# A change to a kernel

A Trainium2 kernel in Tile. Each change is traced through the code before it is run; then its result is given, and at the end why.

## The inputs

From the reference program:

~~~python
D_MODEL = 1024
BATCH = 1
SEQ = 1024
DEPTH = 2
GRID_W = 64
CTX_LEN = 256
EPS = 1e-6
ROPE_BASE = 10000.0
CONV_CH = 256
CONV_K = 31
RET_HEADS = 4
RET_DK = 64
RET_DV = 64
RET_CHUNK = 64
MLA_HEADS = 8
MLA_Q_RANK = 256
MLA_KV_RANK = 128
MLA_NOPE = 64
MLA_ROPE = 32
MLA_V = 64
D_MIX = CONV_CH + RET_HEADS * RET_DV + MLA_HEADS * MLA_V
PROJ_SIZES = (2 * CONV_CH, RET_HEADS * RET_DK, RET_HEADS * RET_DK, RET_HEADS * RET_DV, RET_HEADS * RET_DV,
              MLA_Q_RANK, MLA_KV_RANK, MLA_ROPE)
D_IN = 2 * CONV_CH + 2 * RET_HEADS * RET_DK + 2 * RET_HEADS * RET_DV + MLA_Q_RANK + MLA_KV_RANK + MLA_ROPE
D_FF = ((8 * D_MODEL // 3 + 255) // 256) * 256
ATTN_BLOCK = 128
kernel_name = "hybrid_conv_retention_mla_dit_block"
_drawn_inputs = setup_inputs
def setup_inputs(seed: int = 0) -> dict:
    key = jax.random.key(seed)
    ks = iter(jax.random.split(key, 32))
    L = DEPTH
    def nrm(shape, scale):
        return jax.random.normal(next(ks), shape, jnp.float32) * scale
    def gain(n):
        return 1.0 + nrm((L, n), 0.02)
    base = jnp.log1p(-jnp.power(2.0, -5.0 - jnp.arange(RET_HEADS, dtype=jnp.float32)))
    return {
        "x": nrm((BATCH, SEQ, D_MODEL), 1.0),
        "c": nrm((BATCH, D_MODEL), 1.0),
        "ctx": nrm((BATCH, CTX_LEN, D_MODEL), 1.0),
        "c_ctx": nrm((D_MODEL,), 1.0),
        "mod_w": nrm((L, D_MODEL, 6 * D_MODEL), 0.5 * D_MODEL ** -0.5),
        "mod_b": nrm((L, 6 * D_MODEL), 0.02),
        "pre1_g": gain(D_MODEL),
        "post1_g": gain(D_MODEL),
        "pre2_g": gain(D_MODEL),
        "post2_g": gain(D_MODEL),
        "w_in": nrm((L, D_MODEL, D_IN), D_MODEL ** -0.5),
        "conv_w": nrm((L, CONV_K, CONV_CH), CONV_K ** -0.5),
        "conv_b": nrm((L, CONV_CH), 0.02),
        "conv_ln_g": gain(CONV_CH),
        "conv_ln_b": nrm((L, CONV_CH), 0.02),
        "ret_log_decay": base[None, None, :] * jnp.exp(nrm((L, 2, RET_HEADS), 0.1)),
        "ret_gn_g": gain(RET_HEADS * RET_DV),
        "mla_q_norm_g": gain(MLA_Q_RANK),
        "mla_w_uq": nrm((L, MLA_Q_RANK, MLA_HEADS * (MLA_NOPE + MLA_ROPE)), MLA_Q_RANK ** -0.5),
        "mla_kv_norm_g": gain(MLA_KV_RANK),
        "mla_w_ukv": nrm((L, MLA_KV_RANK, MLA_HEADS * (MLA_NOPE + MLA_V)), MLA_KV_RANK ** -0.5),
        "w_out": nrm((L, D_MIX, D_MODEL), D_MIX ** -0.5),
        "ffn_w_in": nrm((L, D_MODEL, 2 * D_FF), D_MODEL ** -0.5),
        "ffn_w_out": nrm((L, D_FF, D_MODEL), D_FF ** -0.5),
    }
def setup_inputs(seed=0):
    import zlib
    import numpy as np
    out = dict(_drawn_inputs(seed))
    spreads = {}
    factors = {'pre1_g': 4.381,
     'post1_g': 6.546,
     'pre2_g': 5.027,
     'post2_g': 6.865,
     'conv_b': 5.706,
     'conv_ln_g': 35.566,
     'conv_ln_b': 36.165,
     'ret_gn_g': 8.0,
     'mla_q_norm_g': 8.0,
     'mla_kv_norm_g': 8.0}
    for name, (base, spread) in spreads.items():
        noise = np.random.default_rng([zlib.crc32(name.encode()), seed]).standard_normal(out[name].shape)
        drawn = base * np.exp(spread * noise) if base else spread * noise
        out[name] = __import__('jax').numpy.asarray(drawn.astype(out[name].dtype))
    for name, factor in factors.items():
        out[name] = (out[name] * factor).astype(out[name].dtype)
    return out
~~~

## The kernel

This version passes the check below. Parts that the changes do not touch are left out, as marked.

~~~python
import math
from contextlib import ExitStack
import numpy as np
import concourse.bass as bass
import concourse.tile as tile
from concourse import mybir
from concourse.masks import make_identity
F32 = mybir.dt.float32
F32R = mybir.dt.float32r
BF16 = mybir.dt.bfloat16
AF = mybir.ActivationFunctionType
ALU = mybir.AluOpType
AX = mybir.AxisListType
PSUM = bass.MemoryType.PSUM
DRAM = bass.MemoryType.DRAM
D = 1024
T = 1024
TC = 256
L = 2
EPS = 1e-6
CH = 256
KW = 31
PADC = KW // 2
H_RET = 4
H_MLA = 8
NOPE = 64
ROPE = 32
DQ = NOPE + ROPE
FF = 2816
NJ = FF // 128
KT = D // 128
LAT = list(range(8))
CTX = [8, 9]
NTOK = T + TC
SCALE = DQ ** -0.5
NV = 89 + 48
def body(tc, I, out):
    nc = tc.nc
    mult, add, sub = ALU.mult, ALU.add, ALU.subtract
    def pool(name, bufs=1, space=None, side=None):
        kw = {}
        if space is not None:
            kw["space"] = space
        if side is not None:
            kw["side"] = side
        return tc.tile_pool(name=name, bufs=bufs, reuse_waits="tile", **kw)
# ... lines 47 to 52 left out
    drp = es.enter_context(tc.tile_pool(name="dram", bufs=1, space=DRAM))
    pst = [None]
    pools = {}
    def psum(**tags):
        if pst[0] is not None:
            pst[0].close()
        pst[0] = ExitStack()
        pools.clear()
        for tag, bufs in tags.items():
            pools[tag] = pst[0].enter_context(pool(f"ps_{tag}", bufs, PSUM))
    def bank(tag="mm", cols=512):
        return pools[tag].tile([128, cols], F32, name=tag, tag=tag)
    def tt(out, a, b, op, eng=None):
        (eng or nc.vector).tensor_tensor(out=out, in0=a, in1=b, op=op)
    def split(h, l, t, heng=None, leng=None):
        if heng is None:
            nc.scalar.copy(h, t)
        else:
            heng.tensor_copy(h, t)
        tt(l, t, h, sub, leng)
    def piece(src, n=1024, heng=None, leng=None):
        raw = rawp.tile([128, 1024], F32, name="raw", tag="raw")
        nc.sync.dma_start(out=raw[:, :n], in_=src)
        h = whp.tile([128, 1024], F32R, name="wh", tag="wh")
        l = wlp.tile([128, 1024], F32R, name="wl", tag="wl")
        split(h[:, :n], l[:, :n], raw[:, :n], heng, leng or nc.gpsimd)
        return h, l
    def mms(ps, xs, start=True, stop=True):
        for i, (a, b) in enumerate(xs):
            nc.tensor.matmul(ps, lhsT=a, rhs=b, start=start and i == 0, stop=stop and i == len(xs) - 1)
    class Ticks:
        def __init__(self):
            self.n, self.k, self.q = 0, 0, []
        def later(self, d, f, *a):
            self.q.append((self.n + d, self.k, f, a))
            self.k += 1
        def run(self, until):
            while True:
                due = sorted(x[:2] for x in self.q if x[0] <= until)
                if not due:
                    return
                i = next(i for i, x in enumerate(self.q) if x[:2] == due[0])
                _, _, f, a = self.q.pop(i)
                f(*a)
        def tick(self):
            self.n += 1
            self.run(self.n)
        def flush(self):
            while self.q:
                self.tick()
# ... lines 103 to 105 left out
    ident = cp.tile([128, 128], F32, name="ident")
    make_identity(nc, ident)
    cin = cp.tile([128, KT, 2], F32, name="cin")
    nc.sync.dma_start(out=cin, in_=I["cond"])
    vec = cp.tile([128, L, NV], F32, name="vec")
    O_PRE, O_CW, O_CB, O_LG, O_LB, O_GN, O_QN, O_KN, O_MB = (0, 8), 16, 78, 80, 82, 84, 86, 88, 89
    mh = cp.tile([128, 1], F32, name="mh")
    nc.vector.memset(mh, -0.5)
    ones = cp.tile([128, 2], F32, name="ones")
    nc.vector.memset(ones, 1.0)
    fold = cp.tile([5, 2], F32, name="fold")
    posd = cp.tile([128, 2, 128], F32, name="posd")
    posc = cp.tile([128, 4], F32, name="posc")
    cw = cp.tile([128, L, 2 * KW], F32, name="cw")
    cs = cp.tile([128, KT, 2], F32, name="cs")
# ... lines 121 to 123 left out
    cst = cp.tile([128, KT, 2, 2], F32R, name="cst")
# ... lines 125 to 127 left out
    def load_consts():
        nc.sync.dma_start(out=vec, in_=I["vecs"].rearrange("l p n -> p l n"))
        nc.sync.dma_start(out=fold, in_=I["fold"])
    def decay_tables():
# ... lines 132 to 134 left out
        for l in range(L):
            lg = cp.tile([128, 2, H_RET], F32, name=f"lg{l}")
            nc.sync.dma_start(out=lg, in_=I["decay"][l:l + 1, :].to_broadcast([128, 2 * H_RET]))
            d = cp.tile([128, H_RET, 128], F32, name=f"dT{l}")
# ... lines 139 to 143 left out
            x_ = cp.tile([128, 2, H_RET], F32, name=f"xi{l}")
            z_ = cp.tile([128, 2, H_RET], F32, name=f"zeta{l}")
            g_ = cp.tile([128, H_RET], F32, name=f"gC{l}")
# ... lines 147 to 151 left out
    def rstd_of(ss, n, w=1):
        v = smp.tile([128, 4], F32, name="rv", tag="rv")
        nc.vector.tensor_scalar(out=v[:, :w], in0=ss, scalar1=1.0 / n, scalar2=EPS, op0=mult, op1=add)
        r = smp.tile([128, 4], F32, name="rr", tag="rr")
        tt(r[:, :w], v[:, :w], mh.to_broadcast([128, w]), ALU.pow, nc.gpsimd)
        return r
    modA, modS, modG = {}, {}, {}
    def mod_mm(l, s, mp, rp, tag, leng):
        rows = mp.tile([5, 1024], F32, name="rows", tag="rows")
        nc.sync.dma_start(out=rows[4:5, :], in_=I["mod_b"][l, s:s + 1, :])
        ps = [bank(tag) for _ in range(2)]
        for k in range(KT):
            raw = rp.tile([128, 1024], F32, name="raw", tag="raw")
            nc.sync.dma_start(out=raw, in_=I["mod_w"][l, k * 128:k * 128 + 128, s * D:s * D + D])
            h = whp.tile([128, 1024], F32R, name="wh", tag="wh")
            w = wlp.tile([128, 1024], F32R, name="wl", tag="wl")
# ... lines 168 to 174 left out
        if s in (2, 5):
            g = mp.tile([2, 1024], F32, name="grow", tag="grow")
# ... lines 177 to 182 left out
            gd = [drp.tile([1, 1024], F32, name=f"gd{l}{s}{w}") for w in range(2)]
# ... lines 184 to 190 left out
        t = cp.tile([128, KT, 2], F32, name=f"mv{l}{s}")
# ... lines 192 to 201 left out
    def mod_vec(l, s, ws, mp, tag):
        accs = {w: mp.tile([128, 1024], F32, name=f"macc{w}", tag=f"macc{w}") for w in ws}
        for k in range(KT):
            raw = rawp.tile([128, 1024], F32, name="raw", tag="raw")
# ... lines 206 to 212 left out
        if s in (2, 5):
            gd = []
            for w in ws:
                g = mp.tile([1, 1024], F32, name="grow", tag="grow")
                b = mp.tile([1, 1024], F32, name="brow", tag="brow")
# ... lines 218 to 225 left out
                d = drp.tile([1, 1024], F32, name=f"gd{l}{s}{w}")
# ... lines 227 to 231 left out
        t = cp.tile([128, KT, 2], F32, name=f"mv{l}{s}")
# ... lines 233 to 246 left out
    class Feat:
        def __init__(self, p, tag):
            self.h, self.l = [], []
            for g, n in enumerate((512, 512, 256)):
                self.h.append(p.tile([128, KT, n], F32R, name=f"{tag}h{g}"))
                self.l.append(p.tile([128, KT, n], F32R, name=f"{tag}l{g}"))
        def tok(self, k, t):
            g, o = (t // 4, (t % 4) * 128)
            return self.h[g][:, k, o:o + 128], self.l[g][:, k, o:o + 128]
        def grp(self, k, g):
            return self.h[g][:, k, :], self.l[g][:, k, :]
    def rms_tile(x, xn, junk):
        ss = smp.tile([128, 2], F32, name="ss", tag="ss")
        for i in range(2):
            nc.scalar.activation(out=junk[i], in_=x[:, i * 512:i * 512 + 512], func=AF.Square, accum_out=ss[:, i:i + 1])
        s1 = smp.tile([128, 1], F32, name="s1", tag="s1")
        tt(s1, ss[:, 0:1], ss[:, 1:2], add)
        r = rstd_of(s1, D)
        for i in range(2):
            nc.vector.tensor_scalar_mul(xn[i], x[:, i * 512:i * 512 + 512], r[:, :1])
    def modulate_pair(feat, tp, xns, tiles, A, S, tag, raw=None):
        w = 1 if tiles[0] >= 8 else 0
        g, o = tiles[0] // 4, (tiles[0] % 4) * 128
        for k0 in range(0, KT, 2):
# ... lines 271 to 280 left out
            t = tp.tile([128, 2, 256], F32, name="ht", tag="ht")
# ... lines 282 to 286 left out
    for t in LAT:
        xcur[t] = I["x"][0, t * 128:t * 128 + 128, :]
    for t in CTX:
        xcur[t] = I["ctx"][0, (t - 8) * 128:(t - 8) * 128 + 128, :]
    def load_x(tp, t):
        x = tp.tile([128, D], F32, name="x", tag="x")
        nc.sync.dma_start(out=x, in_=xcur[t])
        return x
    def halves(a):
        return a[:, 0:512], a[:, 512:1024]
    def postnorm(x, ys, us, G, dst, xeng):
        ss = smp.tile([128, 2], F32, name="ss2", tag="ss2")
        junk = smp.tile([128, 512], BF16, name="junk", tag="junk", bufs=1)
        for i, y in enumerate(ys):
            nc.scalar.activation(out=junk, in_=y, func=AF.Square, accum_out=ss[:, i:i + 1])
        s1 = smp.tile([128, 1], F32, name="s1", tag="s1")
# ... lines 303 to 309 left out
    def new_x(l, i, t):
        if l == L - 1 and i == 1:
            return out[0, t * 128:t * 128 + 128, :]
        d = drp.tile([128, D], F32, name=f"xs{l}{i}{t}")
        xcur[t] = d
        return d
    def load_G(tp, l, i, w):
        G = tp.tile([128, D], F32, name="G", tag="G")
        nc.sync.dma_start(out=G, in_=modG[l, i][w].to_broadcast([128, D]))
        return G
    GR = [(0, 512), (512, 512), (1024, 256)]
    psum(mm=2, tr=4, aux=2)
    featp = ExitStack()
    feat = Feat(featp.enter_context(pool("hT0", side="right")), "f0")
    front = ExitStack()
    tp = front.enter_context(pool("pre0", 2))
    with ExitStack() as st:
        tp1 = st.enter_context(pool("pre1"))
        rp = st.enter_context(pool("praw", 5))
        raw0 = tp1.tile([128, KT, 512], F32, name="raw0")
        def norm_tile(t):
            x = load_x(tp, t)
            xn = tp.tile([128, D], F32, name="xn", tag="xn", bufs=4)
            rms_tile(x, halves(xn), halves(xn))
            return halves(xn)
# ... lines 335 to 337 left out
        for s in (1, 0):
            mod_mm(0, s, tp1, rp, "mm", nc.vector)
        A, S = modA[0, 0], modS[0, 0]
        for k in range(KT):
            t = tp.tile([128, 512], F32, name="ht", tag="ht")
            nc.scalar.activation(out=t, in_=raw0[:, k], func=AF.Identity, scale=A[:, k, 0:1], bias=S[:, k, 0:1])
            split(feat.h[0][:, k], feat.l[0][:, k], t, nc.vector, nc.vector)
    def front_pair(a):
        xns = [norm_tile(a), norm_tile(a + 1)]
        tk.later(6, modulate_pair, feat, tp, xns, (a, a + 1), A, S, "aux")
    for i, a in enumerate((4, 6, 8)):
        tk.later(6 * i, front_pair, a)
    for l in range(L):
        last = l == L - 1
        tiles = LAT if last else LAT + CTX
        kvt = LAT + CTX
        groups = GR[:2] if last else GR
        V = vec[:, l]
        f_, b_ = slice(0, 64), slice(64, 128)
        if l == 0:
            psum(mm=4, rx=1, ry=1, aux=2)
        mix = {t: drp.tile([128, 4, 128], F32, name=f"mix{l}{t}") for t in tiles}
        cts, cvs, rts, sts = ExitStack(), ExitStack(), ExitStack(), ExitStack()
        cvp = cvs.enter_context(pool(f"conv{l}", side="right"))
        CW = 15 + T + 15 + (0 if last else TC + 15)
        AW = CW - 30
        y0 = cvp.tile([128, 2, CW], F32, name=f"cy{l}")
# ... lines 365 to 372 left out
        for g, (o, n) in enumerate(groups):
            for ct in range(2):
                pp = [bank("mm") for _ in range(2)]
                for hf in range(2):
                    for k in range(KT):
# ... lines 378 to 384 left out
                th = cvp.tile([128, 512], F32, name="th", tag="th")
# ... lines 386 to 393 left out
        acc = cvs.enter_context(pool(f"cacc{l}", side="right")).tile([128, 2, AW], F32, name=f"cacc{l}")
        rtp = rts.enter_context(pool(f"ret{l}"))
        ST = rtp.tile([128, 10, 256], F32, name=f"ST{l}")
        sp = sts.enter_context(pool(f"stage{l}", 2))
        nc.vector.memset(ST[:, 0, :], 0.0)
        def conv_taps():
            for ct in range(2):
                for j in range(KW):
                    w = cw[:, l, ct * KW + j:ct * KW + j + 1]
                    if j == 0:
                        nc.vector.tensor_scalar(out=acc[:, ct, :], in0=y0[:, ct, 0:AW], scalar1=w,
                                                scalar2=V[:, O_CB + ct:O_CB + ct + 1], op0=mult, op1=add)
                    else:
                        nc.vector.scalar_tensor_tensor(out=acc[:, ct, :], in0=y0[:, ct, j:j + AW], scalar=w, in1=acc[:, ct, :],
                                                       op0=mult, op1=add)
                    yield
        taps = conv_taps()
        def load_chunk(name, ncol):
            return [piece(I[name][l, kp], 2 * ncol) for kp in range(4)]
        def project(pcs, ncol, t):
            ps = bank("mm")
            for k in range(KT):
                wh, wl = pcs[k // 2]
                c = slice((k % 2) * ncol, (k % 2) * ncol + ncol)
                xh, xl = feat.tok(k, t)
                mms(ps[:, :ncol], [(xh, wh[:, c]), (xl, wh[:, c]), (xh, wl[:, c])], k == 0, k == KT - 1)
                if k % 2:
                    tk.tick()
            return ps
        def rope_tm(p, dst, tab, nh, f):
            w = 4 * f
            n = nh * w
            m1 = p.tile([128, 256], F32, name="m1", tag="m1", bufs=1)
            m2 = p.tile([128, 256], F32, name="m2", tag="m2", bufs=1)
# ... lines 428 to 439 left out
        def by_head(a):
            return a.rearrange("p (h d) -> p h d", h=H_RET)
        def evac_kv(t, ps):
            kv = sp.tile([128, 512], F32, name="kv", tag="kv")
            if t < 8:
                nc.scalar.copy(kv, ps)
                tab = sp.tile([128, 2, 64], F32, name="rk", tag="rk")
# ... lines 447 to 451 left out
            if t in tiles:
                kvd[t] = drp.tile([128, 512], F32, name=f"kvd{l}{t}")
                nc.sync.dma_start(out=kvd[t], in_=kv)
            kz = sp.tile([128, H_RET, 2, 64], F32, name="kz", tag="kz")
# ... lines 456 to 458 left out
        def states(t, kv, kz):
# ... lines 460 to 465 left out
            if bo[t] < 9:
                nc.scalar.copy(ST[b_, bo[t] + 1, :], pu[b_, :256])
            if t == kvt[-1]:
                for i in range(9):
                    for h in range(H_RET):
# ... lines 471 to 473 left out
        def evac_qg(t, ps):
            q = sp.tile([128, 512], F32, name="qg", tag="qg", bufs=4)
            nc.scalar.copy(q[:, :256], ps[:, :256])
            if t < 8:
                tab = sp.tile([128, 2, 64], F32, name="rk", tag="rk")
                nc.sync.dma_start(out=tab, in_=I["rope_ret"][0, t])
                rope_tm(sp, q[:, :256], tab, H_RET, 16)
            th = sp.tile([128, 256], F32, name="thg", tag="thg", bufs=1)
            nc.scalar.activation(out=th, in_=ps[:, 256:], func=AF.Tanh, scale=0.5)
            nc.vector.scalar_tensor_tensor(out=q[:, 256:], in0=th, scalar=1.0, in1=ps[:, 256:], op0=add, op1=mult)
            qx = sp.tile([128, H_RET, 2, 64], F32, name="qx", tag="kz")
            for i in range(2):
                tt(qx[:, :, i, :], by_head(q[:, :256]), xi[l][:, i, :].unsqueeze(2).to_broadcast([128, H_RET, 64]), mult)
            kv = sp.tile([128, 512], F32, name="kv2", tag="kv2", bufs=3)
            nc.sync.dma_start(out=kv, in_=kvd[t])
            tk.later(4, ret_transposes, t, q, qx, kv)
        def ret_transposes(t, q, qx, kv):
# ... lines 491 to 496 left out
            kqT = sp.tile([128, 512], F32, name="kqT", tag="kqT")
            nc.scalar.copy(kqT, pk)
            qxT = sp.tile([128, 512], F32, name="qxT", tag="qxT")
            nc.scalar.copy(qxT, px)
            stt = sp.tile([128, 256], F32, name="stt", tag="stt", bufs=1)
# ... lines 502 to 504 left out
        def ret_scores(t, q, kv, kqT, qxT, stt):
            pe = (bank("ry"), bank("rx"))
            for h in range(H_RET):
                hr = slice((h % 2) * 64, (h % 2) * 64 + 64)
                c = (h // 2) * 128
                nc.tensor.matmul(pe[h % 2][:, c:c + 128], lhsT=kqT[hr, c:c + 128], rhs=kqT[hr, 256 + c:384 + c],
                                 start=True, stop=True)
            AT = sp.tile([128, H_RET, 128], F32, name="AT", tag="AT", bufs=1)
            for i in range(2):
                tt(AT[:, i::2, :], pe[i][:, :256].rearrange("p (h c) -> p h c", h=2), dT[l][:, i::2, :], mult)
            tk.later(2, ret_values, t, q, kv, qxT, stt, AT)
        def ret_values(t, q, kv, qxT, stt, AT):
            po = bank("aux")
            for h in range(H_RET):
                c = slice(h * 64, h * 64 + 64)
                nc.tensor.matmul(po[:, c], lhsT=AT[:, h, :], rhs=kv[:, 256 + h * 64:320 + h * 64], start=True, stop=False)
                nc.tensor.matmul(po[:, c], lhsT=qxT[:, h * 128:h * 128 + 128], rhs=stt[:, c], start=False, stop=True)
            st6 = sp.tile([128, H_RET, 6], F32, name="st6", tag="st6")
            mv = sp.tile([128, H_RET, 2], F32, name="mv", tag="mv")
            for h in range(H_RET):
                nc.vector.bn_stats(out=st6[:, h, :], in_=po[:, h * 64:h * 64 + 64])
                nc.vector.bn_aggr(out=mv[:, h, :], in_=st6[:, h, :])
            r = rstd_of(mv[:, :, 1], 1, H_RET)
            z = sp.tile([128, 256], F32, name="z", tag="z")
            mb = sp.tile([128, H_RET], F32, name="mb", tag="mb")
            nc.vector.scalar_tensor_tensor(out=mb, in0=mv[:, :, 0], scalar=-1.0, in1=r[:, :H_RET], op0=mult, op1=mult)
            for h in range(H_RET):
                c = slice(h * 64, h * 64 + 64)
                nc.scalar.activation(out=z[:, c], in_=po[:, c], func=AF.Identity, scale=r[:, h:h + 1], bias=mb[:, h:h + 1])
            nc.vector.scalar_tensor_tensor(out=z, in0=z, scalar=0.5, in1=q[:, 256:], op0=mult, op1=mult)
            tk.later(5, ret_store, t, z)
        def ret_store(t, z):
            pt = bank("aux")
            for i in range(2):
                nc.tensor.transpose(pt[:, i * 128:i * 128 + 128], z[:, i * 128:i * 128 + 128], ident)
            m = sp.tile([128, 2, 128], F32, name="rm", tag="rm", bufs=1)
            for i in range(2):
                nc.scalar.activation(out=m[:, i, :], in_=pt[:, i * 128:i * 128 + 128], func=AF.Copy,
                                     scale=V[:, O_GN + i:O_GN + i + 1])
            nc.sync.dma_start(out=mix[t][:, 2:4, :], in_=m)
        def some_taps(n):
            for _ in range(n):
                next(taps, None)
        pcs = load_chunk("w_kv", 512)
        for t in kvt:
            evac_kv(t, project(pcs, 512, t))
            some_taps(4)
# ... lines 552 to 556 left out
        pcs = load_chunk("w_c", 416)
        first = [(t, project(pcs, 416, t)) for t in kvt[:2]]
        tk.flush()
        sts.close()
        rts.close()
        cT = [cts.enter_context(pool(f"cT{l}{x}")).tile([128, 3, NTOK], F32R, name=f"cT{l}{x}") for x in "hl"]
        sts = ExitStack()
        sc = sts.enter_context(pool(f"stagec{l}", 2))
        krd = drp.tile([32, NTOK], F32, name=f"krd{l}")
        def evac_cq(t, ps):
            ss = smp.tile([128, 2], F32, name="ss2", tag="ss2")
            cq = sc.tile([128, 416], F32, name="cq", tag="cq", bufs=3)
            nc.scalar.copy(cq, ps[:, :416])
            junk = sc.tile([128, 256], F32, name="junk", tag="junk")
# ... lines 571 to 575 left out
            if t < 8:
                tab = sc.tile([128, 2, 32], F32, name="rkr", tag="rkr")
# ... lines 578 to 580 left out
        def cq_transposes(t, cq):
# ... lines 582 to 585 left out
            ct = sc.tile([128, 4, 128], F32, name="ct", tag="ct")
# ... lines 587 to 590 left out
            c = slice(t * 128, t * 128 + 128)
            split(cT[0][:, :, c], cT[1][:, :, c], ct[:, :3, :], nc.vector, nc.vector)
            nc.sync.dma_start(out=krd[:, c], in_=ct[:32, 3, :])
        def conv_norm(t):
            c = t * 128 if t < 8 else (t * 128 + 15)
            ps = bank("ry")
            for i in range(2):
                nc.tensor.transpose(ps[:, i * 128:i * 128 + 128], acc[:, i, c:c + 128], ident)
            st6 = sc.tile([128, 6], F32, name="cst6", tag="cst6")
            mv = sc.tile([128, 2], F32, name="cmv", tag="cmv")
            nc.vector.bn_stats(out=st6, in_=ps[:, :256])
            nc.vector.bn_aggr(out=mv, in_=st6)
            r = rstd_of(mv[:, 1:2], 1)
            z = sc.tile([128, 256], F32, name="cz", tag="cz")
            nc.vector.tensor_scalar(out=z, in0=ps[:, :256], scalar1=mv[:, 0:1], scalar2=r[:, :1], op0=sub, op1=mult)
            tk.later(4, conv_store, t, z)
        def conv_store(t, z):
            pt = bank("rx")
            for i in range(2):
                nc.tensor.transpose(pt[:, i * 128:i * 128 + 128], z[:, i * 128:i * 128 + 128], ident)
            w = sc.tile([128, 2, 128], F32, name="cwv", tag="cwv")
            for i in range(2):
                nc.scalar.activation(out=w[:, i, :], in_=pt[:, i * 128:i * 128 + 128], func=AF.Identity,
                                     scale=V[:, O_LG + i:O_LG + i + 1], bias=V[:, O_LB + i:O_LB + i + 1])
            th = sc.tile([128, 2, 128], F32, name="cth", tag="cth")
            nc.scalar.activation(out=th, in_=w, func=AF.Tanh, scale=0.5)
            nc.vector.tensor_scalar(out=th, in0=th, scalar1=0.5, scalar2=0.5, op0=mult, op1=add)
            tt(w, w, th, mult, nc.gpsimd)
            nc.sync.dma_start(out=mix[t][:, 0:2, :], in_=w)
        for t, ps in first:
            evac_cq(t, ps)
        for i, t in enumerate(kvt[2:]):
            for j in range(2):
                if 2 * i + j < len(tiles):
                    tk.later(1 + 2 * j, conv_norm, tiles[2 * i + j])
            evac_cq(t, project(pcs, 416, t))
        tk.flush()
        sts.close()
        cvs.close()
        featp.close()
        ats = ExitStack()
        kp_ = ats.enter_context(pool(f"attk{l}", 2, side="right"))
        qp_ = ats.enter_context(pool(f"attq{l}", 3, side="right"))
        vd = drp.tile([10, 128, 512], F32, name=f"vd{l}")
        attd = [drp.tile([128, 4, n], F32, name=f"attd{l}{g}") for g, (_, n) in enumerate(groups)]
        nq = groups[-1][0] + groups[-1][1]
        heads, qs = {}, {}
        def load_head(h):
            u = heads[h] = Unit()
            u.k = kp_.tile([DQ, NTOK], F32, name="kq", tag="kq")
            nc.sync.dma_start(out=u.k[0:NOPE, :], in_=kd[h // 2][(h % 2) * 64:(h % 2) * 64 + 64, :])
            nc.sync.dma_start(out=u.k[NOPE:DQ, :], in_=krd)
            u.q = kp_.tile([DQ, NTOK], F32, name="kq", tag="kq")
            nc.sync.dma_start(out=u.q[:, :nq], in_=qd[h][:, :nq])
        def load_v(h):
            u = heads[h]
            u.v = kp_.tile([128, 10, 64], F32, name="vr", tag="vr")
            nc.sync.dma_start(out=u.v, in_=vd[:, :, h * 64:h * 64 + 64].rearrange("t p d -> p t d"))
        def split_k(h, heng=None, leng=None):
            u = heads[h]
            u.kh = kp_.tile([DQ, NTOK], F32R, name="kh", tag="kh")
            u.kl = kp_.tile([DQ, NTOK], F32R, name="kl", tag="kl")
            if heng is None:
                nc.scalar.copy(u.kh, u.k)
            else:
                heng.tensor_copy(u.kh, u.k)
            tt(u.kl, u.k, u.kh, sub, leng or nc.gpsimd)
        def split_v(h):
            u = heads[h]
            u.vhl = kp_.tile([128, 10, 128], F32R, name="vhl", tag="vhl")
            split(u.vhl[:, :, 0:64], u.vhl[:, :, 64:128], u.v, None, nc.gpsimd)
        def split_q(h, g, leng=None):
            o, n = groups[g]
            if n == 512:
                qh = qp_.tile([DQ, 512], F32R, name="qh", tag="qh")
                ql = qp_.tile([DQ, 512], F32R, name="ql", tag="ql")
            else:
                qh = qp_.tile([DQ, n], F32R, name="qch", tag="qch", bufs=1)
                ql = qp_.tile([DQ, n], F32R, name="qcl", tag="qcl", bufs=1)
            split(qh, ql, heads[h].q[:, o:o + n], None, leng or nc.gpsimd)
            qs[h, g] = qh, ql
        prs = ExitStack()
        rtab = prs.enter_context(pool(f"rtab{l}", side="right")).tile([128, 2, T], F32, name=f"rtab{l}")
        nc.sync.dma_start(out=rtab, in_=I["rope_q"])
        pp2 = prs.enter_context(pool(f"prep{l}", 3, side="right"))
        kd = [drp.tile([128, NTOK], F32, name=f"kd{l}{i}") for i in range(4)]
        qd = [drp.tile([DQ, NTOK], F32, name=f"qd{l}{i}") for i in range(H_MLA)]
        wh, wl = piece(I["w_ukv"][l])
        for o, n in GR:
            for pr in range(4):
                ps = bank("mm")
                c = slice(pr * 128, pr * 128 + 128)
                xh, xl = cT[0][:, 2, o:o + n], cT[1][:, 2, o:o + n]
                mms(ps[:, :n], [(wh[:, c], xh), (wh[:, c], xl), (wl[:, c], xh)])
                t = pp2.tile([128, 512], F32, name="kt", tag="kt")
                nc.vector.tensor_copy(t[:, :n], ps[:, :n])
                nc.sync.dma_start(out=kd[pr][:, o:o + n], in_=t[:, :n])
        wq = [piece(I["w_uq"][l, k]) for k in range(2)]
        def qproj(ps, ci, o, n):
            c = slice(ci * 128, ci * 128 + 128)
            for k in range(2):
                xh, xl = cT[0][:, k, o:o + n], cT[1][:, k, o:o + n]
                mms(ps, [(wq[k][0][:, c], xh), (wq[k][0][:, c], xl), (wq[k][1][:, c], xh)], k == 0, k == 1)
        def q_nope(pr):
            for o, n in groups:
                ps = bank("mm")
                qproj(ps[:, :n], pr, o, n)
                t = pp2.tile([128, 512], F32, name="qt", tag="qt")
                nc.scalar.activation(out=t[:, :n], in_=ps[:, :n], func=AF.Copy, scale=SCALE)
                for i in range(2):
                    nc.sync.dma_start(out=qd[2 * pr + i][0:NOPE, o:o + n], in_=t[i * 64:i * 64 + 64, :n])
        def q_rope(qu):
            for o, n in groups:
                ps = bank("mm")
                qproj(ps[:, :n], 4 + qu, o, n)
                t = pp2.tile([128, 512], F32, name="qr", tag="qr")
                if o < T:
                    ps2 = bank("mm")
                    qproj(ps2[:, :n], 6 + qu, o, n)
                    t2 = pp2.tile([128, 512], F32, name="qr2", tag="qr2")
                    tt(t[:, :n], ps[:, :n], rtab[:, 0, o:o + n], mult)
                    tt(t2[:, :n], ps2[:, :n], rtab[:, 1, o:o + n], mult)
                    tt(t[:, :n], t[:, :n], t2[:, :n], add, nc.gpsimd)
                else:
                    nc.vector.tensor_scalar_mul(t[:, :n], ps[:, :n], SCALE)
                for i in range(4):
                    nc.sync.dma_start(out=qd[4 * qu + i][NOPE:DQ, o:o + n], in_=t[i * 32:i * 32 + 32, :n])
        def values(t_):
            ps = bank("aux")
            c = slice(t_ * 128, t_ * 128 + 128)
            xh, xl = cT[0][:, 2, c], cT[1][:, 2, c]
            mms(ps, [(xh, wh[:, 512:]), (xl, wh[:, 512:]), (xh, wl[:, 512:])])
            t = pp2.tile([128, 512], F32, name="vt", tag="kt")
            nc.scalar.copy(t, ps)
            nc.sync.dma_start(out=vd[t_], in_=t)
        q_rope(0)
        for t_ in kvt:
            values(t_)
        q_nope(0)
        for pr in range(1, 4):
            if pr == 2:
                load_head(0)
                load_v(0)
                split_k(0, nc.vector, nc.vector)
                split_q(0, 0, nc.vector)
                q_rope(1)
            q_nope(pr)
        prs.close()
        cts.close()
        def load_wo(hf):
            wo_pcs[hf] = [piece(I["w_out"][l, hf, kp], leng=None if kp % 2 else nc.vector) for kp in range(4)]
        wo_pcs = {}
        psum(S=2, po=1, mm=1)
        pp_ = ats.enter_context(pool(f"attp{l}", 2, side="right"))
        tp_ = ats.enter_context(pool(f"attt{l}", 2, side="right"))
        sm_ = ats.enter_context(pool(f"atts{l}", 1, side="right"))
        onesq = sm_.tile([128, 64], F32, name="onesq")
        nc.vector.memset(onesq, 1.0)
        NCH = 3
        def scores(u, ps):
            nk = len(u.kts) * 128
            k0 = u.kts[0] * 128
            for c in range(0, nk, 512):
                n = min(512, nk - c)
                kc = slice(k0 + c, k0 + c + n)
                mms(ps[:, c:c + n], [(u.qh, u.hd.kh[:, kc]), (u.ql, u.hd.kh[:, kc]), (u.qh, u.hd.kl[:, kc])])
            u.nm = smp.tile([128, 1], F32, name="nm", tag="nm")
            nc.vector.reduce_max(out=u.nm, in_=ps[:, :nk], axis=AX.X, negate=True)
            u.ps = ps[:, :nk]
        def exponentials(u, P):
            nc.scalar.activation(out=P, in_=u.ps, func=AF.Exp, bias=u.nm, accum_out=u.sm)
            u.P = P
        def diagonals(us):
            n = len(us)
            rs = smp.tile([128, 4], F32, name="rs", tag="rs")
            i = us[0].a // 128
            nc.vector.reciprocal(rs[:, :n], us[0].sums[:, i:i + n])
            for j, u in enumerate(us):
                u.dg = sm_.tile([128, 128], F32, name="dg", tag="dg", bufs=5)
                nc.scalar.activation(out=u.dg, in_=ident, func=AF.Copy, scale=rs[:, j:j + 1])
        def weights(us, ps):
            for i, u in enumerate(us):
                nc.tensor.matmul(ps[:64, i * 128:i * 128 + 128], lhsT=onesq, rhs=u.dg, start=True, stop=True)
        def store(h, g, a, o1):
            nc.sync.dma_start(out=attd[g][(h % 2) * 64:(h % 2) * 64 + 64, h // 2, a:a + o1.shape[1]], in_=o1)
        def blocks(us, T1):
            PT = tp_.tile([128, 4, 4, 320], F32, name="PT", tag="PT")
            for s in range(4):
                for a in range(4):
                    c = (a + s) % 4
                    nc.sync.dma_start(out=PT[32 * c:32 * c + 32, a], in_=T1[32 * a:32 * a + 32, c])
            us[0].PT = PT
            us[0].ch = {}
        def split_chunk(us, i):
            h = whp.tile([128, 1024], F32R, name="wh", tag="wh").rearrange("p (q n) -> p q n", n=64)
            w = wlp.tile([128, 1024], F32R, name="wl", tag="wl").rearrange("p (q n) -> p q n", n=64)
            src = us[0].PT.rearrange("p a u n -> p (a u) n")[:, :, i * 64:i * 64 + 64]
            split(h, w, src, None, nc.gpsimd)
            us[0].ch[i] = (h, w)
        def weigh_chunk(us, i):
            u = us[0]
            if i == 0:
                u.po = bank("po")
            def part(x):
                for j in range(2):
                    nc.tensor.matmul(u.po, lhsT=u.hd.vhl[:, 2 * i + j, :], rhs=u.ch[i][x][:, :, j * 32:j * 32 + 32],
                                     start=i + j + x == 0, stop=i == NCH - 1 and j + x == 2)
            part(0)
            src = u.PT.rearrange("p a u n -> p (a u) n")
            n = 10 - 2 * NCH
            for j in range(2 * NCH + i * n // (NCH - 1), 2 * NCH + min((i + 1) * n // (NCH - 1), n)):
                nc.tensor.matmul(u.po[:64], lhsT=u.hd.v[:, j, :], rhs=src[:, :, j * 32:j * 32 + 32], start=False, stop=False)
            if i == NCH - 1:
                pr = bank("mm")
                weights(us, pr)
            part(1)
            if i < NCH - 1:
                return
            o = rawp.tile([128, 1024], F32, name="raw", tag="raw")
            nc.scalar.copy(o[:64, 512:], u.po[64:128, :])
            nc.scalar.copy(o[:64, :512], pr[:64])
            soon.append((normalise, us, o))
        def normalise(us, o):
            u = us[0]
            o1, o2 = o[:64, :512], o[:64, 512:]
            tt(o2, u.po[0:64, :], o2, add)
            tt(o1.rearrange("p (u a i) -> p u a i", u=4, a=4), o2.rearrange("p (a u i) -> p u a i", u=4, a=4),
               o1.rearrange("p (u a i) -> p u a i", u=4, a=4), mult, nc.gpsimd)
            steps.later(1, store, u.h, u.g, 0, o1)
        def direct_transposes(us):
            nkt = len(us[0].kts)
            n = len(us)
            ps = bank("S", 1536) if n == 1 else bank("mm")
            for i, u in enumerate(us):
                for j in range(nkt):
                    nc.tensor.transpose(ps[:, (j * n + i) * 128:(j * n + i) * 128 + 128], u.P[:, j * 128:j * 128 + 128], ident)
            soon.append((direct_evacuate, us, ps[:, :n * nkt * 128]))
        def direct_evacuate(us, ps):
            diagonals(us)
            nc.scalar.copy(us[0].t[:, :ps.shape[1]], ps)
        def direct_weigh(us):
            u, n = us[0], len(us) * 128
            po = bank("mm")
            for j, kt in enumerate(u.kts):
                nc.tensor.matmul(po[:64, :n], lhsT=u.hd.v[:, kt, :], rhs=u.t[:, j * n:j * n + n],
                                 start=j == 0, stop=j == len(u.kts) - 1)
            weights(us, po[:, 256:])
            soon.append((direct_normalise, us, po))
        def direct_normalise(us, po):
            u, n = us[0], len(us) * 128
            o1 = rawp.tile([128, 1024], F32, name="raw", tag="raw")[:64]
            nc.scalar.copy(o1[:, :n], po[:64, :n])
            tt(o1[:, :n], o1[:, :n], po[:64, 256:256 + n], mult)
            steps.later(1, store, u.h, u.g, u.a, o1[:, :n])
        todo = [(h, g) for h in range(H_MLA) for g in range(2)]
        steps, mids, soon = Ticks(), Ticks(), []
        def block_transpose(u, T1):
            nc.vector.transpose(out=T1[:, :, u.a // 128].rearrange("p c (k i) -> p k c i", i=32),
                                in_=u.P.rearrange("p (k c i) -> p k c i", c=4, i=32))
        def after(u, us, T1):
            if T1 is None:
                return
            block_transpose(u, T1)
            if u is not us[-1]:
                return
            blocks(us, T1)
            for i in range(NCH):
                steps.later(5 + i, split_chunk, us, i)
                mids.later(6 + i, weigh_chunk, us, i)
            steps.later(5 + NCH - 1, diagonals, us)
        def late():
            while soon:
                f, *x = soon.pop(0)
                f(*x)
        def context_units(h):
            us = []
            rc = rawp.tile([128, 1024], F32, name="raw", tag="raw")
            ps = bank("S", 1536)
            sums = smp.tile([128, 4], F32, name="sums", tag="sums", bufs=6)
            for a in range(2):
                u = Unit()
                u.h, u.g, u.a, u.hd, u.kts = h, 2, a * 128, heads[h], CTX
                u.qh, u.ql = (x[:, a * 128:a * 128 + 128] for x in qs[h, 2])
                u.sums, u.sm, u.t = sums, sums[:, a:a + 1], rc[:, 512:]
                us.append(u)
                scores(u, ps[:, a * 512:])
            for a, u in enumerate(us):
                exponentials(u, rc[:, a * 256:a * 256 + 256])
            mids.later(1, direct_transposes, us)
            mids.later(2, direct_weigh, us)
        prev = None
        with tc.manual_schedule():
            for ti, (h, g) in enumerate(todo):
                if ti == len(todo) - 1:
                    steps.later(8, load_wo, 0)
                if g == 0:
                    if not last:
                        steps.later(1, split_q, h, 2)
                    if h:
                        mids.later(1 if last else 2, load_v, h)
                    else:
                        steps.later(1, split_q, 0, 1)
                    if h < H_MLA - 1:
                        mids.later(1 if last else 2, load_head, h + 1)
                    steps.later(4, split_v, h)
                elif g == 1 and h < H_MLA - 1:
                    steps.later(1, split_k, h + 1)
                    steps.later(2, split_q, h + 1, 0)
                    steps.later(4, split_q, h + 1, 1)
                us = []
                direct = ti in (0, len(todo) - 1)
                T1 = tp_.tile([128, 4, 4, 320], F32, name="T1", tag="T1" if ti else "PT")
                if not ti:
                    t = tp_.tile([128, 4, NTOK], F32, name="t", tag="PT")
                sums = smp.tile([128, 4], F32, name="sums", tag="sums", bufs=6)
                for a in range(4):
                    u = Unit()
                    u.h, u.g, u.a, u.hd, u.kts = h, g, a * 128, heads[h], kvt
                    u.qh, u.ql = (x[:, a * 128:a * 128 + 128] for x in qs[h, g])
                    u.sums, u.sm = sums, sums[:, a:a + 1]
                    us.append(u)
                    if direct:
                        P = T1.rearrange("p c u n -> p (c u n)")[:, a * NTOK:a * NTOK + NTOK]
                    else:
                        P = pp_.tile([128, NTOK], F32, name="P", tag="P")
                    scores(u, bank("S", 1536))
                    mids.tick()
                    exponentials(u, P)
                    if prev is not None:
                        after(*prev)
                    late()
                    prev = (u, us, None if direct else T1)
                    if direct:
                        if ti:
                            u.t = pp_.tile([128, NTOK], F32, name="P", tag="P")
                        else:
                            u.t = t[:, a]
                        mids.later(1 + a, direct_transposes, [u])
                        mids.later(3 + a, direct_weigh, [u])
                    if not last and a == 3 and g == (h < H_MLA - 1):
                        context_units(h)
                    steps.tick()
            while mids.q or steps.q or soon:
                mids.tick()
                late()
                steps.tick()
        ats.close()
        psum(mm=4, tr=4)
        featp = ExitStack()
        feat = Feat(featp.enter_context(pool(f"hT{l}b", side="right")), f"f{l}b")
        ws = ExitStack()
        w1 = ws.enter_context(pool(f"wo{l}"))
        w2 = ws.enter_context(pool(f"wo2{l}", 2))
        ys = {t: w1.tile([128, 512], F32, name=f"ys{l}{t}") for t in tiles}
        G = None
        prv = []
        seq = [(hf, t) for hf in range(2) for t in tiles]
        ms = {}
        def fetch(i):
            if i < len(seq):
                mr = w2.tile([128, 8, 128], F32, name="mr", tag="mr")
                t = seq[i][1]
                nc.sync.dma_start(out=mr[:, 0:4], in_=mix[t])
                nc.sync.dma_start(out=mr[:, 4:8], in_=attd[t // 4][:, :, t % 4 * 128:t % 4 * 128 + 128])
                m = [w2.tile([128, 8, 128], F32R, name=f"m_{x}", tag=f"m_{x}") for x in "hl"]
                split(m[0], m[1], mr, nc.vector, nc.gpsimd)
                ms[i] = m
        fetch(0)
        fetch(1)
        todo = iter(())
        mvs = ExitStack()
        if l == 0:
            mp = mvs.enter_context(pool("mod0"))
            def mods():
                for s in (2, 4, 3):
                    yield from mod_vec(0, s, (0, 1), mp, "tr")
            todo = mods()
        for i, (hf, t) in enumerate(seq):
            if hf == 1 and t == 0:
                for _ in todo:
                    pass
                mvs.close()
                w3 = ws.enter_context(pool(f"wo3{l}", 2))
            if t == 0:
                if hf:
                    load_wo(1)
                pcs = wo_pcs[hf]
            m_h, m_l = ms.pop(i)
            ps = bank("mm")
            for k in range(KT):
                wh, wl = pcs[k // 2]
                c = slice((k % 2) * 512, (k % 2) * 512 + 512)
                mms(ps, [(m_h[:, k], wh[:, c]), (m_l[:, k], wh[:, c]), (m_h[:, k], wl[:, c])], k == 0, k == KT - 1)
                if k % 2:
                    tk.tick()
                    next(todo, None)
            fetch(i + 2)
            if hf == 0:
                nc.scalar.copy(ys[t], ps)
                continue
            y1 = w3.tile([128, 512], F32, name="y1", tag="y1", bufs=5)
            if t in (0, 8):
                G = load_G(w1, l, 0, 0 if t < 8 else 1)
            x = load_x(w3, t)
            postnorm(x, (ys[t], ps), (ys[t], y1), G, new_x(l, 0, t), nc.vector)
            rms_tile(x, (ys[t], y1), (ys[t], y1))
            prv.append((ys[t], y1))
            if len(prv) == 2:
                tk.later(10, modulate_pair, feat, w3, prv, (t - 1, t), modA[l, 1], modS[l, 1], "tr")
                prv = []
        tk.flush()
        ws.close()
        psum(pu=2, pg=2, po=4)
        fs = ExitStack()
        yp = fs.enter_context(pool(f"fy{l}"))
        ya = [yp.tile([128, 1024], F32, name=f"ya{l}{t}") for t in tiles]
        gps = ExitStack()
        gp = gps.enter_context(pool(f"fg{l}", 3, side="right"))
        f3 = gps.enter_context(pool(f"ft{l}", 2, side="right"))
        mvs = ExitStack()
        todo = iter(())
        if not last:
            mp = mvs.enter_context(pool(f"mv{l}"))
            def mods():
                yield from mod_vec(0, 5, (0, 1), mp, "po")
                for s in range(6):
                    yield from mod_vec(1, s, (0, 1) if s < 2 else (0,), mp, "po")
            todo = mods()
        def ffn_in(pcs, g):
            o, n = groups[g]
            pu, pg = bank("pu"), bank("pg")
            for hf, ps in enumerate((pg, pu)):
                for k in range(KT):
                    wh, wl = pcs[k // 4]
                    c = (k % 4) * 256 + (1 - hf) * 128
                    xh, xl = feat.grp(k, g)
                    mms(ps[:, :n], [(wh[:, c:c + 128], xh), (wh[:, c:c + 128], xl), (wl[:, c:c + 128], xh)], k == 0, k == KT - 1)
                    if k % 2:
                        tk.tick()
            th = f3.tile([128, 512], F32, name="fth", tag="fth")
            nc.scalar.activation(out=th[:, :n], in_=pg[:, :n], func=AF.Tanh, scale=0.5)
            nc.vector.scalar_tensor_tensor(out=th[:, :n], in0=th[:, :n], scalar=1.0, in1=pg[:, :n], op0=add, op1=mult)
            nc.vector.scalar_tensor_tensor(out=th[:, :n], in0=th[:, :n], scalar=0.5, in1=pu[:, :n], op0=mult, op1=mult)
            gh = gp.tile([128, 512], F32R, name="gh", tag="gh")
            gl = gp.tile([128, 512], F32R, name="gl", tag="gl")
            split(gh[:, :n], gl[:, :n], th[:, :n], None, nc.gpsimd)
            return gh, gl
        def ffn_out(j, t, hf, c, gh, gl, wh, wl):
            d = slice(hf * 512, hf * 512 + 512)
            ps = bank("po")
            mms(ps, [(gh[:, c], wh[:, d]), (gl[:, c], wh[:, d]), (gh[:, c], wl[:, d])])
            y = ya[t][:, d]
            if j == 0:
                nc.scalar.copy(y, ps)
            else:
                tt(y, y, ps, add)
        for j in range(NJ):
            pcs = [piece(I["ffn_in"][l, j, kh]) for kh in range(2)]
            pc = piece(I["ffn_out"][l, j])
            for g, (o, n) in enumerate(groups):
                gh, gl = ffn_in(pcs, g)
                for i in range(n // 64):
                    tk.later(3 + i, ffn_out, j, o // 128 + i // 2, i % 2, slice(i // 2 * 128, i // 2 * 128 + 128), gh, gl, *pc)
                for _ in range(1 if j % 4 else 2):
                    next(todo, None)
        for _ in todo:
            pass
        tk.flush()
        mvs.close()
        gps.close()
        psum(mm=4, rx=1, ry=1, aux=2)
        front = fs
        e1 = fs.enter_context(pool(f"ep{l}"))
        e3 = fs.enter_context(pool(f"ep3{l}", 8 if last else 2))
        xs, Gs = {}, {}
        def residual(t, l=l):
            w = 0 if t < 8 else 1
            if w not in Gs:
                Gs[w] = load_G(e1, l, 1, w)
            xs[t] = load_x(e3, t)
            postnorm(xs[t], halves(ya[t]), halves(ya[t]), Gs[w], new_x(l, 1, t),
                     nc.gpsimd if l < L - 1 or t in (4, 6) else nc.vector)
        def next_norm(t):
            rms_tile(xs[t], halves(ya[t]), halves(ya[t]))
        def next_pair(t, l=l):
            modulate_pair(feat, e3, [halves(ya[t]), halves(ya[t + 1])], (t, t + 1), modA[l + 1, 0], modS[l + 1, 0], "aux")
        def tile_pair(t):
            for f in (residual, next_norm):
                f(t)
                f(t + 1)
            tk.later(6, next_pair, t)
# ... lines 1082 to 1094 left out
def _rope(pos, f):
    inv = np.float32(10000.0) ** (-np.arange(f, dtype=np.float32) / np.float32(f))
    ang = pos.astype(np.float32)[:, None] * inv[None, :].astype(np.float32)
    return np.cos(ang).astype(np.float32), np.sin(ang).astype(np.float32)
def _tables():
    row, col = np.arange(T) // 64, np.arange(T) % 64
    def tab(f):
        cr, sr = _rope(row, f)
        cc, sc = _rope(col, f)
        return np.concatenate([cr, cr, cc, cc], 1), np.concatenate([-sr, sr, -sc, sc], 1)
# ... lines 1105 to 1109 left out
    rope_q = np.stack([np.tile(c8.T, (4, 1)), np.tile(s8.T, (4, 1))], 1) * np.float32(SCALE)
# ... lines 1111 to 1117 left out
def _layout(i):
    a = {k: np.asarray(v) for k, v in i.items()}
    o = {"x": a["x"], "ctx": a["ctx"]}
    def fm(v, n):
        return v.reshape(n, 128).T
# ... lines 1123 to 1134 left out
    def chunks(w, n, kk):
        K, N = w.shape[1:]
        w = w.reshape(L, K // (128 * kk), kk, 128, N // n, n)
        return w.transpose(0, 4, 1, 3, 2, 5).reshape(L, N // n, K // (128 * kk), 128, kk * n)
    o["mod_w"] = a["mod_w"]
    w = a["w_in"]
    def pairs(u, g):
        n = u.shape[2] // 128
        w = np.stack([u.reshape(L, D, n, 128), g.reshape(L, D, n, 128)], 3).reshape(L, D, n * 256)
        return chunks(w, 256, 4)
# ... lines 1145 to 1160 left out
def kernel(**inputs):
    import concourse.bacc as bacc
    from concourse.bass_utils import run_bass_kernel_spmd
    arrays = {f"in_{k}": v for k, v in _layout(inputs).items()}
    nc = bacc.Bacc("TRN2", target_bir_lowering=False, num_devices=1)
    aps = {k[3:]: nc.dram_tensor(k, v.shape, mybir.dt.from_np(v.dtype), kind="ExternalInput").ap() for k, v in arrays.items()}
    out = nc.dram_tensor("out_0", (1, T, D), F32, kind="ExternalOutput").ap()
    with tile.TileContext(nc) as tc:
        body(tc, aps, out)
    r = run_bass_kernel_spmd(nc, [arrays], core_ids=[0])
    return r.results[0]["out_0"]
~~~

## The check

Each version is built for the chip and then run in the instruction-level simulator with its race detector on. The run must end, and the outputs must be finite and agree with the reference within bounds. A version can fail by a data race, a semaphore race, a deadlock, NaN or inf, wrong values, a read of memory that it has not written, or a refusal by the build. The simulator fills memory that was never written with NaN and refuses most reads of bytes that still belong to an earlier tile. Tile gives a tile its slot at its first write; tiles of one tag take their slots in the order in which the code first writes them, while other ready work may be reordered; a deadlock over slots is found when the kernel is built.

## Change 1, to the kernel above

~~~diff
--- before.py
+++ after.py
@@ -746,7 +746,7 @@
         sm_ = ats.enter_context(pool(f"atts{l}", 1, side="right"))
         onesq = sm_.tile([128, 64], F32, name="onesq")
         nc.vector.memset(onesq, 1.0)
-        NCH = 3
+        NCH = 4
         def scores(u, ps):
             nk = len(u.kts) * 128
             k0 = u.kts[0] * 128
~~~

### Trace

1. One hunk, one line: `NCH` goes from 3 to 4. It touches the ranges in `weigh_chunk`, the delays in `after`, the tags `wh`/`wl`, `dg` (`bufs=5`), and the PSUM tags `po` (1 slot), `mm` (1 slot) and `S` (2 slots) of `psum(S=2, po=1, mm=1)`.

2. Are all ten key tiles still weighed once? Split chunks use `vhl[:, 2 * i + j, :]`, so i=0..3 gives 0..7. The remainder has n=2: i=0 gives range(8,8), i=1 range(8,9), i=2 range(9,10), i=3 range(10,10). Tiles 8 and 9 appear once each. The source columns `i * 64:i * 64 + 64` end at 256 of 320. This closes.

3. Accumulation flags: `start=i + j + x == 0` is true only for the first matmul into `po`, and stop only at i=3, j=1, x=1. All others add, over 512 columns of one bank. The extra matmuls write rows 0..63 after `part(0)` has set the bits. This closes.

4. Clocks. Number the unit iterations from 0. In iteration m, `mids.tick()` comes before `after(*prev)`, so `after` sees mids.n = m+1 and steps.n = m. Split i is due at steps m+5+i, the end of iteration m+4+i. Weigh i is due at mids m+7+i, iteration m+6+i. Each split precedes its weigh. The last weigh moves from iteration m+8 to m+9, and `diagonals` from the end of m+6 to the end of m+7.

5. Is `po` free for the next group? Groups are 4 iterations apart. Weighs run in m+6..m+9, the next group starts in m+10, and `normalise` runs from `late()` in m+9. This closes.

6. Are the `dg` slots enough beside the context units? Layer 0 calls `context_units(h)` when `a == 3 and g == (h < H_MLA - 1)`. For h=1 that is ti=3, iteration 15, where mids.n=16. `direct_transposes` is due at 17 (iteration 16) and `direct_weigh` at 18 (iteration 17).
   The group ti=1 is not direct, and its `after` finishes in iteration 8. Its `diagonals` is due at steps 16, the end of iteration 15: four `dg` tiles are written. Its `weigh_chunk(3)`, which reads them through `weights(us, pr)`, is due at mids 9+9=18, iteration 17.

7. Iteration 16: `direct_transposes` handles two units, so `ps` is `bank("mm")`, the only `mm` slot. `late()` then runs `direct_evacuate`, whose order is `diagonals(us)` and then `nc.scalar.copy(us[0].t[:, :ps.shape[1]], ps)`. This `diagonals` writes two more `dg` tiles: the fifth takes the last slot, the sixth needs one of the four from ti=1. Those are released only by the `weights` of iteration 17.

8. Could the Tensor engine reach those `weights` meanwhile? In iteration 17 `weigh_chunk(3)` has the earlier key among those due at 18, so it runs before the context `direct_weigh`. Its `pr = bank("mm")` needs the slot held by the context transposes, which only the `nc.scalar.copy` of step 7 frees. That copy stands behind the sixth `dg` activation on ScalarE, whose queue is strict FIFO according to the Trainium skill's PSUM page, and the region is under `tc.manual_schedule()`.
   The cycle: sixth `dg` waits for `weights`; `weights` waits for `mm`; `mm` waits for the copy; the copy stands behind the sixth `dg`.

9. Does the same collision exist at `NCH = 3`? There `diagonals` falls at the end of iteration 14 and `weigh_chunk(2)` is due at mids 17. Its key is older than that of `direct_transposes`, also due at 17. So `weights` takes `mm` first, `nc.scalar.copy(o[:64, :512], pr[:64])` evacuates it, the four `dg` tiles are released, and only then come the two context tiles. The delay of one iteration is what inverts the order.

10. Another place: `load_wo(0)` is queued with `steps.later(8, ...)` at steps.n=60, due at 68. `split_chunk(3)` of ti=14 is also due at 68 with a later key. So four `wo` pieces are allocated before the fifth `wh`/`wl` pair, and they live until the output projection. With four slots that would be a second cycle. The pool lines for `whp` and `wlp` are left out, so this stays open and is not needed.

11. Head values: in layer 1 `load_v` is due before `weigh_chunk(3)`, but chunk 3 reads no `u.hd.v` (step 2), and chunk 2 is queued ahead of it. This closes.

12. Weighing: arithmetic and indices are sound. The cycle of step 8 comes from printed slot counts and fixed order, in layer 0 at head 1, before any output exists. The forecast is a slot deadlock found when the kernel is built.

Verdict before the run: it deadlocks (chance of passing: 3 in 100).

### Result

The version deadlocked.

~~~text
DeadlockException: Deadlock detected!
Tile dg_4733 (needed by I-4734, InstActivation from kernel.py::770) is waiting for a slot of tag 'dg' (without tag= or offset=, a tile's tag is its name) of pool 'atts0' (bufs=5); all of that tag's slots are held by dg_4673, dg_4675, dg_4677, dg_4679, dg_4731.
Tile mm_4759 (needed by I-4760, InstMatmult from kernel.py::773) is waiting for a slot of tag 'mm' (without tag= or offset=, a tile's tag is its name) of pool 'ps_mm' (bufs=1); all of that tag's slots are held by mm_4705.
Tile kq_4779 (needed by I-4780, InstDMACopy from kernel.py::644) is waiting for a slot of tag 'kq' (without tag= or offset=, a tile's tag is its name) of pool 'attk0' (bufs=2); all of that tag's slots are held by kq_4498, kq_4776.
If the tiles on a line above must be live at the same time, raise bufs= for their tag or give some of them another tag.
  line 1168, in kernel: with tile.TileContext(nc) as tc:
~~~

## Trying a fix

Steps 7 and 8 found it: dg_4733 is the sixth `dg`, mm_4705 the context transposes, mm_4759 the `pr` of `weigh_chunk(3)`. Moving the context calls one iteration later restores the order without more slots; `load_wo` of step 10 likely needs the same shift.

~~~diff
--- before.py
+++ after.py
@@ -877,11 +877,11 @@
             for a, u in enumerate(us):
                 exponentials(u, rc[:, a * 256:a * 256 + 256])
-            mids.later(1, direct_transposes, us)
-            mids.later(2, direct_weigh, us)
+            mids.later(2, direct_transposes, us)
+            mids.later(3, direct_weigh, us)
         prev = None
         with tc.manual_schedule():
             for ti, (h, g) in enumerate(todo):
                 if ti == len(todo) - 1:
-                    steps.later(8, load_wo, 0)
+                    steps.later(5 + NCH, load_wo, 0)
                 if g == 0:
                     if not last:
~~~

At mids 18 `weigh_chunk(3)` has the older key, so it frees `mm` and four `dg` tiles before the context transposes. `load_wo` comes due at 69, after the last split at 68. No tile is added. The context `raw` tile lives one iteration longer, across the same neighbours as at `NCH = 3`; the left-out slot counts of `raw` and `wh` are the remaining risk. A pass is likely. Chance of passing: 88 in 100.

The patched version passed the check.

The run confirms that the two shifts together pass (not run on a chip); neither was tested alone. By the printed ticks and keys, the context shift removes the cycle of step 8 and keeps `NCH = 4`. It gives up one iteration of lead for the context transposes and weighing, and `load_wo(0)` gives up one too. That second shift guesses at the left-out `whp` and `wlp` lines. In `direct_evacuate`, copying before `diagonals(us)` is another place to mend, untested.

## Why change 1 failed

The deciding rule comes from the message and the code. Where the release of the only slot of one tag stands behind a wait for a slot of a second tag, a holder of the second tag must be able to finish without the first slot. Before the change the order of ticks and keys protected `direct_evacuate`: the group's `weights` took and freed `mm` before the context pair asked for it.

On a chip. The build stops while the instructions are being ordered, so no program exists and nothing reaches a chip.

The trace in hindsight. The forecast was right. Steps 6 to 8 decided it and hold: recounted, `diagonals` falls at steps 8+5+3=16, the last weigh at mids 9+9=18 and the context transposes at mids 17.

The trace did not mention the `kq` wait. It is a follower: head 3's `u.q` waits for head 2's, whose last reader `split_q(2, 2)` also stands behind the stalled activation.

Step 10 rests on the left-out pool lines of `whp` and `wlp`. The runs do not settle it, because the patched version moves `load_wo(0)` to steps 69, behind the last split at 68.

To carry over. When a change lengthens a delayed-step pipeline under a manual schedule, recompute the due ticks and tie-breaking keys against every other user of the small tags. Look for an evacuation that first allocates from one full tag while it holds the single slot of another.
